# A change to a kernel

A Trainium2 kernel in raw Bass. Each change is traced through the code before it is run; then its result is given, and at the end why.

## The inputs

From the reference program:

~~~python
D_MODEL = 1024
BATCH = 1
SEQ = 256
DEPTH = 2
CHUNK = 64
HEAD_DIM = 64
ATT_HEADS = 8
ATT_KV_HEADS = 2
ATT_GROUP = ATT_HEADS // ATT_KV_HEADS
WINDOW = 128
WIN_CHUNKS = WINDOW // CHUNK
RET_HEADS = 4
RET_QK_DIM = 64
RET_V_DIM = 128
D_ATT = ATT_HEADS * HEAD_DIM
D_KV = ATT_KV_HEADS * HEAD_DIM
D_RQK = RET_HEADS * RET_QK_DIM
D_RET = RET_HEADS * RET_V_DIM
D_MIX = D_ATT + D_RET
D_IN = D_ATT + 2 * D_KV + 2 * D_RQK + 2 * D_RET
SPLIT_POINTS = [D_ATT, D_ATT + D_KV, D_ATT + 2 * D_KV, D_ATT + 2 * D_KV + D_RQK,
                D_ATT + 2 * D_KV + 2 * D_RQK, D_ATT + 2 * D_KV + 2 * D_RQK + D_RET]
N_BUCKETS = 32
MAX_DISTANCE = 128
D_FF = 2816
N_EXPERTS = 8
TOP_K = 2
N_DENSE = (DEPTH + 1) // 2
N_MOE = DEPTH // 2
EPS = 1e-6
NEG = -1e30
kernel_name = "hybrid_swa_sink_retention_moe_block"
f32 = jnp.float32
_drawn_inputs = setup_inputs
def setup_inputs(seed: int = 0) -> dict:
    key = jax.random.key(seed)
    ks = jax.random.split(key, 16)
    nrm = lambda k, shape, scale: jax.random.normal(k, shape, f32) * scale
    return {
        "x": nrm(ks[0], (BATCH, SEQ, D_MODEL), 1.0),
        "ln_mix": 1.0 + nrm(ks[1], (DEPTH, D_MODEL), 0.02),
        "w_in": nrm(ks[2], (DEPTH, D_MODEL, D_IN), D_MODEL ** -0.5),
        "w_out": nrm(ks[3], (DEPTH, D_MIX, D_MODEL), D_MIX ** -0.5),
        "rel_bias_table": nrm(ks[4], (N_BUCKETS, ATT_HEADS), 0.5),
        "sinks": nrm(ks[5], (DEPTH, ATT_HEADS), 1.0),
        "ln_ffn": 1.0 + nrm(ks[6], (DEPTH, D_MODEL), 0.02),
        "ffn_w_gate": nrm(ks[7], (N_DENSE, D_MODEL, D_FF), D_MODEL ** -0.5),
        "ffn_w_up": nrm(ks[8], (N_DENSE, D_MODEL, D_FF), D_MODEL ** -0.5),
        "ffn_w_down": nrm(ks[9], (N_DENSE, D_FF, D_MODEL), D_FF ** -0.5),
        "router_w": nrm(ks[10], (N_MOE, D_MODEL, N_EXPERTS), D_MODEL ** -0.5),
        "exp_w_gate": nrm(ks[11], (N_MOE, N_EXPERTS, D_MODEL, D_FF), D_MODEL ** -0.5),
        "exp_w_up": nrm(ks[12], (N_MOE, N_EXPERTS, D_MODEL, D_FF), D_MODEL ** -0.5),
        "exp_w_down": nrm(ks[13], (N_MOE, N_EXPERTS, D_FF, D_MODEL), D_FF ** -0.5),
        "ln_final": 1.0 + nrm(ks[14], (D_MODEL,), 0.02),
    }
def setup_inputs(seed=0):
    import zlib
    import numpy as np
    out = dict(_drawn_inputs(seed))
    spreads = {}
    factors = {'sinks': 3.158, 'ln_final': 2.878}
    for name, (base, spread) in spreads.items():
        noise = np.random.default_rng([zlib.crc32(name.encode()), seed]).standard_normal(out[name].shape)
        drawn = base * np.exp(spread * noise) if base else spread * noise
        out[name] = __import__('jax').numpy.asarray(drawn.astype(out[name].dtype))
    for name, factor in factors.items():
        out[name] = (out[name] * factor).astype(out[name].dtype)
    return out
~~~

## The kernel

This version passes the check below. Parts that the changes do not touch are left out, as marked.

~~~python
from contextlib import ExitStack
import numpy as np
import concourse.bass as bass
from concourse import mybir
F32 = mybir.dt.float32
F32R = mybir.dt.float32r
I32 = mybir.dt.int32
ALU = mybir.AluOpType
ACT = mybir.ActivationFunctionType
AX = mybir.AxisListType.X
P = 128
SEQ, D_MODEL, DEPTH = 256, 1024, 2
TT = SEQ // P
DK = D_MODEL // P
CHUNK, HEAD_DIM = 64, 64
NCH = SEQ // CHUNK
ATT_HEADS, KV_HEADS = 8, 2
PAIRS = ATT_HEADS // 2
RET_HEADS, RET_V = 4, 128
D_ATT = ATT_HEADS * HEAD_DIM
D_IN = 2304
COL_K, COL_V = 512, 640
COL_RQ, COL_RV, COL_RG = 768, 1280, 1792
N_BUCKETS, MAX_DISTANCE = 32, 128
D_FF = 2816
N_EXPERTS = 8
N_PAIRS = N_EXPERTS // 2
EPS = 1e-6
NEG = -1e30
REL = 192
UNIT = 2048
ALIGN = 128
PIECE = UNIT // 2
RING = 11
HIGHS, LOWS = 6, 3
IN_N = 256
IN_UNITS = D_IN // IN_N
OUT_UNITS = DK // 2
FC = 256
NJ = D_FF // FC
FT = D_FF // P
GU_UNITS = 2 * NJ
DOWN_UNITS = FT // 2
FFN_UNITS = GU_UNITS + DOWN_UNITS
FFN_PIECES = 2 * FFN_UNITS
GU_PIECES = 2 * GU_UNITS
MIX_UNITS = IN_UNITS + OUT_UNITS
MIX_PIECES = 2 * MIX_UNITS
FRONT_UNITS = 2 * MIX_UNITS + FFN_UNITS
FRONT_PIECES = 2 * FRONT_UNITS
IN_PIECES = 2 * IN_UNITS
E_CHUNKS = [(512 * c, 512) for c in range(5)] + [(2560, 256)]
NC = len(E_CHUNKS)
GATE_WHOLE = {7: (0, 1), 23: (2, 3), 35: (4,), 43: (5,)}
UP_WHOLE = {15: (0, 1), 31: (2, 3), 39: (4,), 43: (5,)}
TURNED = {17: 0, 18: 1, 33: 2, 34: 3, 41: 4, 45: 5}
PICK_TURN = 20
EARLY = 3
WARM_COPY, WARM_CHOICE, WARM_MARK = 2, 10, 5
START_BUSY, FIRST_BUSY = 8, 6
PROB_TURN, RET_TURN, ATT_OUT, RET_OUT, YR_TURN = 12, 13, 14, 17, 20
RET_SCORE = {15: (0, 1), 16: (2, 3)}
EXP_CHUNKS = {7: (0, 1), 8: (2, 3)}
SPREAD_BANKS = (4, 5, 6, 7)
C_ID, C_IOTA, C_TRI, C_ONE, C_DEC = 0, 128, 256, 384, 512
C_COS = C_DEC + RET_HEADS * 256
C_SIN = C_COS + TT * 64
C_RANK = C_SIN + TT * 64
C_ALL = C_RANK + TT * N_EXPERTS
CHOSEN = 1000.0
def constants():
    c = np.zeros((P, C_ALL), np.float32)
    n = np.arange(P)
    c[:, C_ID:C_ID + P] = np.eye(P)
    c[:, C_IOTA:C_IOTA + P] = CHOSEN + n[None, :]
    c[:, C_TRI:C_TRI + P] = n[:, None] < n[None, :]
    c[:, C_ONE:C_ONE + P] = 1.0
    diff = np.arange(256)[None, :] - n[:, None]
    for h in range(RET_HEADS):
        gamma = 1.0 - 2.0 ** (-5.0 - h)
        c[:, C_DEC + 256 * h:C_DEC + 256 * (h + 1)] = np.where(
            diff >= 0, np.exp(np.log(gamma) * np.maximum(diff, 0)), 0.0) / 8.0
    angle = (1.0 / (np.float32(10000.0) ** np.linspace(0, 1, 32, dtype=np.float32))).astype(np.float32)
    theta = (np.arange(SEQ, dtype=np.float32)[:, None] * np.repeat(angle, 2)[None, :]).astype(np.float32)
    sign = np.tile([-1.0, 1.0], 32)
    for t in range(TT):
        rows = theta[t * P:(t + 1) * P].astype(np.float64)
        c[:, C_COS + 64 * t:C_COS + 64 * (t + 1)] = np.cos(rows)
        c[:, C_SIN + 64 * t:C_SIN + 64 * (t + 1)] = np.sin(rows) * sign
        c[:, C_RANK + 8 * t:C_RANK + 8 * (t + 1)] = np.arange(8, 0, -1)
    return c
def bucket_rows():
    rel = np.arange(REL) - 127
    half = N_BUCKETS // 2
    exact = half // 2
    dist = np.abs(rel)
    ratio = np.log(np.maximum(dist, 1).astype(np.float32) / np.float32(exact)).astype(np.float32)
    large = exact + (ratio / np.float32(np.log(MAX_DISTANCE / exact)) * np.float32(half - exact)).astype(np.int32)
    bucket = np.where(rel > 0, half, 0) + np.where(dist < exact, dist, np.minimum(large, half - 1))
    return (np.arange(N_BUCKETS)[:, None] == bucket[None, :]).astype(np.float32)
class Chain:
    def __init__(self, eng, sem):
        self.eng, self.sem, self.n = eng, sem, 0
# ... lines 104 to 107 left out
    def also(self, ins):
        self.n += 1
        ins.then_inc(self.sem, 1)
def trunk(nc, x, ln_mix, w_in, w_out, rel_bias_table, sinks, ln_ffn, ffn_w_gate, ffn_w_up, ffn_w_down,
          router_w, exp_w_gate, exp_w_up, exp_w_down, ln_final, consts, buckets, out):
    with ExitStack() as ctx:
        def sb(name, shape, dt=F32):
            return ctx.enter_context(nc.sbuf_tensor(name, shape, dt))
        def sem(name):
            return ctx.enter_context(nc.semaphore(name))
        gain_col = sb("gain_col", [P, 4 * DK])
        cst = sb("cst", [P, C_ALL])
        bias = sb("bias", [P, PAIRS, 128])
        rstd = sb("rstd", [P, 3, 2])
# ... lines 122 to 134 left out
        esink = sb("esink", [P, 16])
        rden = sb("rden", [P, 16])
        posx = sb("posx", [P, TT, 16])
        gatex = sb("gatex", [P, TT, 16])
        rstd_e = sb("rstd_e", [P, 2])
        table_first = sb("table_first", [P, 1])
        passes_i = sb("passes_i", [P, 1], I32)
        rw_sb = sb("rw_sb", [P, DK, N_EXPERTS])
# ... lines 143 to 149 left out
        x_sb = sb("x_sb", [P, TT, D_MODEL])
# ... lines 151 to 154 left out
        def at(name, offset, shape, dt=F32):
            return nc.alloc_sbuf_tensor_at(name, shape, dt, offset=base_of + offset)
# ... lines 157 to 189 left out
        hid_e = at("hid_e", 30720, [P, 2, 512])
        pick = at("pick", 47104, [P, TT, 2 * P], F32R)
        xg_lo = at("xg_lo", 38912, [P, TT, D_MODEL], F32R)
        oe_hi = at("oe_hi", 30720, [P, D_MODEL], F32R)
        oe_lo = at("oe_lo", 34816, [P, D_MODEL], F32R)
        psum = ctx.enter_context(nc.psum_tensor("psum", [P, 8, 512], F32))
        def bank(b):
            return psum[:, b, :]
        def turned(n, k):
# ... lines 199 to 203 left out
        def proj_bank(layer, u, t):
            return 4 + (2 * u + t + 2 * layer) % 4
        def gate_chunk(c):
            b, col = (c % 2, 0) if c < 5 else (1, 0)
            return psum[:, b, col:col + E_CHUNKS[c][1]]
        def up_chunk(c):
            b, col = (2 + c % 2, 0) if c < 5 else (1, 256)
            return psum[:, b, col:col + E_CHUNKS[c][1]]
# ... lines 212 to 219 left out
        iota = cst[:, C_IOTA:C_IOTA + P]
        tri = cst[:, C_TRI:C_TRI + P]
        ones = cst[:, C_ONE:C_ONE + P]
        skew = nc.dram_tensor("skew", [ATT_HEADS, 64, REL], F32, kind="Internal").ap()
        first_landed = sem("first_landed")
        raw_landed = [sem(f"raw_landed{s}") for s in range(RING)]
        hi_made = sem("hi_made")
        lo_vec = sem("lo_vec")
        piece_used = sem("piece_used")
# ... lines 229 to 238 left out
        rstd_made = sem("rstd_made")
# ... lines 240 to 251 left out
        x_added = sem("x_added")
# ... lines 253 to 257 left out
        e_gate, e_hid = sem("e_gate"), sem("e_hid")
        e_turned, e_hi, e_lo = sem("e_turned"), sem("e_hi"), sem("e_lo")
        picked, gathered, g_hi, g_lo = sem("picked"), sem("gathered"), sem("g_hi"), sem("g_lo")
        pick_turned, put_ready = sem("pick_turned"), sem("put_ready")
        down_half = sem("down_half")
        oe_hi_made, oe_lo_made, spread = sem("oe_hi_made"), sem("oe_lo_made"), sem("spread")
        rstd_gathered, rstd_e_made = sem("rstd_gathered"), sem("rstd_e_made")
        out_made0, out_made1, out_written = sem("out_made0"), sem("out_made1"), sem("out_written")
        zeros_made = sem("zeros_made")
        vec_links, pool_links = sem("vec_links"), sem("pool_links")
        front = []
        for layer in range(DEPTH):
# ... lines 270 to 274 left out
        def landed_by(kind):
            return 32 if kind == "gu" else 16
        front_landed, front_total = [], [0] * RING
        for u, (kind, _, _) in enumerate(front):
# ... lines 279 to 287 left out
        def high_slot(p):
            return w_hi[:, (p - FRONT_PIECES) % HIGHS, :]
        def low_slot(p):
            return w_lo[:, (p - FRONT_PIECES) % LOWS, :]
        def raw_piece(slot, half):
            return raw[:, slot, half * PIECE:(half + 1) * PIECE]
# ... lines 294 to 311 left out
        def high_part_e(act, i, q):
            if q >= FFN_PIECES:
                return
            slot = e_slot[q // 2]
            if q % 2 == 0:
                act.wait_ge(raw_landed[slot], e_total[slot] * i + (front_total[slot] + e_landed[q // 2]))
            act.wait_ge(piece_used, FFN_PIECES * i + (FRONT_PIECES + q - HIGHS + 1))
            nc.scalar.activation(w_hi[:, q % HIGHS, :], raw_piece(slot, q % 2), ACT.Copy).then_inc(hi_made, 1)
        def low_part_e(eng, i, q):
            if q >= FFN_PIECES:
                return
            eng.wait_ge(hi_made, FFN_PIECES * i + (FRONT_PIECES + q + 1))
            eng.wait_ge(piece_used, FFN_PIECES * i + (FRONT_PIECES + q - LOWS + 1))
            eng.tensor_tensor(w_lo[:, q % LOWS, :], raw_piece(e_slot[q // 2], q % 2),
                              w_hi[:, q % HIGHS, :].bitcast(F32), ALU.subtract).then_inc(lo_vec, 1)
# ... lines 327 to 415 left out
        def _(pool):
            pool.dma_start(sink_all[:], sinks.rearrange("l h -> (l h)").partition_broadcast(P)).then_inc(sinks_landed, 16)
            def rope(layer, part):
                u = 3 + part
                pool.wait_ge(proj_act, IN_UNITS * layer + u + 1)
                pool.wait_ge(proj_vec, IN_UNITS * layer + u + 1)
                if part == 0:
                    pool.wait_ge(qk_turned, layer + 1)
                    pool.wait_ge(c_landed, 16)
                for t in range(TT):
                    src = proj[:, t, u * IN_N:(u + 1) * IN_N].rearrange("p (h d) -> p h d", d=64)
                    dst = proj[:, t, part * IN_N:(part + 1) * IN_N].rearrange("p (h d) -> p h d", d=64)
                    tmp = rope_tmp[:, t * IN_N:(t + 1) * IN_N].rearrange("p (h d) -> p h d", d=64)
                    cos = cst[:, C_COS + 64 * t:C_COS + 64 * (t + 1)].unsqueeze(1).to_broadcast([P, 4, 64])
                    sin = cst[:, C_SIN + 64 * t:C_SIN + 64 * (t + 1)].unsqueeze(1).to_broadcast([P, 4, 64])
                    pool.tensor_tensor(dst, src, cos, ALU.mult).then_inc(pool_links, 1)
                    pool.tensor_tensor(tmp[:, :, 0::2], src[:, :, 1::2], sin[:, :, 0::2], ALU.mult).then_inc(pool_links, 1)
                    pool.tensor_tensor(tmp[:, :, 1::2], src[:, :, 0::2], sin[:, :, 1::2], ALU.mult).then_inc(pool_links, 1)
                    done = TT * (2 * layer + part) + t + 1
                    pool.wait_ge(pool_links, 3 * done)
                    pool.tensor_tensor(dst, dst, tmp, ALU.add).then_inc(roped, 1)
                    pool.wait_ge(roped, done)
            first = 0
            for layer in range(DEPTH):
                for s in range(MIX_PIECES):
                    if layer == 0 and s == 3:
                        pool.dma_start(rw_sb[:], router_w[0].rearrange("(k p) e -> p k e", p=P)).then_inc(rw_landed, 16)
                    if s == 5:
                        pool.wait_ge(skew_written, 16)
                        pool.wait_ge(piece_used, first + 1)
                        pool.memset(score[:, 0, :, 0:64], NEG).then_inc(pad_ready, 1)
                    if s == 7:
                        rope(layer, 0)
                    if s == 9:
                        rope(layer, 1)
                    if layer == 1 and s == RET_OUT:
                        pool.wait_ge(att_done, 2)
                        pool.dma_start(gain[:], ln_ffn[1].partition_broadcast(P)).then_inc(gain_landed, 16)
                first += MIX_PIECES + FFN_PIECES
            pool.wait_ge(xg_made, TT)
            pool.dma_start(gain_last, ln_final.partition_broadcast(P)).then_inc(gain_landed, 16)
            pool.wait_ge(route_ready, 1)
            n = pool.value_load(passes_i[0:1, 0:1], min_val=1, max_val=2)
            pool.wait_ge(gain_landed, 32)
            pool.wait_ge(x_added, n * (4 * N_EXPERTS) + 11)
            pool.tensor_tensor(xg[:, 0, :], x_sb[:, 0, :], gain_last, ALU.mult).then_inc(xg_made, 1)
        @block.scalar
        def _(act):
# ... lines 464 to 612 left out
            def gather_high(v, b):
                act.wait_ge(gathered, 4 * v + (b + 1))
                nc.scalar.activation(aT_hi[:, 2 * b:2 * b + 2, :], bank(b).rearrange("p (k t) -> p k t", k=2), ACT.Copy).then_inc(g_hi, 1)
            act.wait_ge(route_ready, 1)
            n_pass = act.value_load(passes_i[0:1, 0:1], min_val=1, max_val=2)
            def output_high(o, last=False, o_pass=0):
                for b in range(2):
                    if last and b == 0:
                        act.wait_ge(down_half, o_pass + 1)
                    else:
                        act.wait_ge(piece_used, FFN_PIECES * o + (FRONT_PIECES + FFN_PIECES))
                    nc.scalar.activation(oe_hi[:, 512 * b:512 * (b + 1)], bank(6 + b), ACT.Copy).then_inc(oe_hi_made, 1)
            def act_expert(r, e):
                i, v, j = N_EXPERTS * r + e, N_PAIRS * r + e // 2, e % 2
                for q in range(EARLY if e == 0 else 0, HIGHS):
                    if e == 0 and q == EARLY:
                        for b in range(4):
                            gather_high(v, b)
                    if e > 0 and j == 0 and q in (2, 3):
                        gather_high(v, q)
                    if e > 0 and q == HIGHS - 1:
                        output_high(i - 1)
                    high_part_e(act, i, q)
                for q in range(FFN_PIECES):
                    for c in GATE_WHOLE.get(q, ()):
                        act.wait_ge(piece_used, FFN_PIECES * i + (FRONT_PIECES + q + 1))
                        if c == 0:
                            act.wait_ge(rstd_e_made, v + 1)
                        if c >= 2:
                            act.wait_ge(e_turned, NC * i + (c - 1))
                        nc.scalar.activation(hid_e[:, c % 2, 0:E_CHUNKS[c][1]], gate_chunk(c), ACT.Silu, scale=rstd_e[:, j:j + 1]).then_inc(e_gate, 1)
                    if q in TURNED:
                        c = TURNED[q]
                        act.wait_ge(e_turned, NC * i + (c + 1))
                        col, width = E_CHUNKS[c]
                        nc.scalar.activation(heT_hi[:, col // P:(col + width) // P, :],
                                             psum[:, 4 + c % 2, 0:width].rearrange("p (k t) -> p k t", t=P), ACT.Copy).then_inc(e_hi, 1)
                    if q == PICK_TURN:
                        act.wait_ge(pick_turned, i + 1)
                        nc.scalar.activation(put[:], psum[:, 6, 0:TT * P], ACT.Copy).then_inc(put_ready, 1)
                    if j == 1 and e < N_EXPERTS - 1 and q in (57, 59):
                        gather_high(v + 1, (q - 57) // 2)
                    high_part_e(act, i, q + HIGHS)
            with act.Fori(0, n_pass) as r:
                with act.If(r > 0):
                    for q in range(EARLY):
                        high_part_e(act, N_EXPERTS * r, q)
                with act.Else():
                    pass
                for e in range(N_EXPERTS):
                    act_expert(r, e)
                output_high(N_EXPERTS * r + N_EXPERTS - 1, True, r)
            nc.scalar.activation(table_first[:], rstd[:, 0, 0:1], ACT.Sqrt)
            for half in range(2):
                for t in range(TT):
                    cols = slice(512 * half, 512 * (half + 1))
                    act.wait_ge(x_added, n_pass * (4 * N_EXPERTS) + (9 + 2 * half + t))
                    nc.scalar.activation(squares[:, t, cols], x_sb[:, t, cols], ACT.Square,
                                         accum_out=ssum_end[:, half, t:t + 1]).then_inc(squared, 1)
            act.wait_ge(var_made, 5)
# ... lines 673 to 677 left out
        def _(dve):
# ... lines 679 to 860 left out
            def wide(c):
                return c.unsqueeze(2).to_broadcast([P, TT, N_EXPERTS])
# ... lines 863 to 882 left out
            def mark_slots(i):
                for t in range(TT):
                    for j in range(2):
                        slot = posx[:, t, i + j:i + j + 1] if isinstance(i, int) else posx[:, t, bass.ds(i + j, 1)]
                        dve.tensor_scalar(pick[:, t, j * P:(j + 1) * P], iota, slot, None, ALU.is_equal).then_inc(picked, 1)
            def gather_low(v, b):
                dve.wait_ge(g_hi, 4 * v + (b + 1))
                dve.tensor_tensor(aT_lo[:, 2 * b:2 * b + 2, :], bank(b).rearrange("p (k t) -> p k t", k=2),
                                  aT_hi[:, 2 * b:2 * b + 2, :].bitcast(F32), ALU.subtract).then_inc(g_lo, 1)
            def rstd_low(v):
                dve.wait_ge(rstd_gathered, v + 1)
                dve.tensor_copy(rstd_e[:], psum[:, 5, 300:302]).then_inc(rstd_e_made, 1)
            def output_low(o):
                for b in range(2):
                    dve.wait_ge(oe_hi_made, 2 * o + (b + 1))
                    cols = slice(512 * b, 512 * (b + 1))
                    dve.tensor_tensor(oe_lo[:, cols], bank(6 + b), oe_hi[:, cols].bitcast(F32), ALU.subtract).then_inc(oe_lo_made, 1)
            def add_output(o):
                dve.wait_ge(x_added, 4 * o + 12)
                for half in range(2):
                    for t in range(TT):
                        dve.wait_ge(spread, 4 * o + (2 * half + t + 1))
                        xs = x_sb[:, t, 512 * half:512 * (half + 1)]
                        dve.scalar_tensor_tensor(out=xs, in0=bank(SPREAD_BANKS[2 * t + half]), scalar=gatex[:, t, bass.ds(o, 1)], in1=xs,
                                                 op0=ALU.mult, op1=ALU.add).then_inc(x_added, 1)
            mark_slots(0)
            link(dve.tensor_scalar(passes_f[:], passes_f[:], float(P), 1.0, ALU.is_gt, ALU.add))
# ... lines 910 to 921 left out
            link(dve.tensor_tensor(part2, e2, part1, ALU.mult))
            link.also(dve.tensor_tensor(gates, hot1, wide(part1), ALU.mult))
            link(dve.tensor_tensor(tmp, hot2, wide(part2), ALU.mult))
            for r in range(2):
                link.also(dve.tensor_tensor(gatex[:, :, 8 * r:8 * r + 8], gates, tmp, ALU.add))
            dve.wait_ge(route_ready, 1)
            n_pass = dve.value_load(passes_i[0:1, 0:1], min_val=1, max_val=2)
            def vec_expert(r, e):
                i, v, j = N_EXPERTS * r + e, N_PAIRS * r + e // 2, e % 2
                for q in range(1 if e == 0 else 0, LOWS):
                    low_part_e(dve, i, q)
                if j == 0:
                    rstd_low(v)
                if e > 0:
                    output_low(i - 1)
                for q in range(FFN_PIECES):
                    if e > 0 and q == 3:
                        add_output(i - 1)
                    for c in UP_WHOLE.get(q, ()):
                        dve.wait_ge(piece_used, FFN_PIECES * i + (FRONT_PIECES + q + 1))
                        dve.wait_ge(e_gate, NC * i + (c + 1))
                        part = hid_e[:, c % 2, 0:E_CHUNKS[c][1]]
                        dve.scalar_tensor_tensor(out=part, in0=up_chunk(c), scalar=rstd_e[:, j:j + 1], in1=part,
                                                 op0=ALU.mult, op1=ALU.mult).then_inc(e_hid, 1)
                    if q in TURNED:
                        c = TURNED[q]
                        dve.wait_ge(e_hi, NC * i + (c + 1))
                        col, width = E_CHUNKS[c]
                        cols = slice(col // P, (col + width) // P)
                        dve.tensor_tensor(heT_lo[:, cols, :], psum[:, 4 + c % 2, 0:width].rearrange("p (k t) -> p k t", t=P),
                                          heT_hi[:, cols, :].bitcast(F32), ALU.subtract).then_inc(e_lo, 1)
                    if j == 1 and e < N_EXPERTS - 1 and q == 48:
                        dve.wait_ge(pick_turned, i + 1)
                        mark_slots(i + 1)
                    if j == 1 and e < N_EXPERTS - 1 and q in (58, 60):
                        gather_low(v + 1, (q - 58) // 2)
                    low_part_e(dve, i, q + LOWS)
                    if j == 0 and q < 2:
                        gather_low(v, 2 + q)
            with dve.Fori(0, n_pass) as r:
                with dve.If(r > 0):
                    dve.wait_ge(pick_turned, N_EXPERTS * r)
                    mark_slots(N_EXPERTS * r)
                    for b in range(2):
                        gather_low(N_PAIRS * r, b)
                    low_part_e(dve, N_EXPERTS * r, 0)
                with dve.Else():
                    pass
                for e in range(N_EXPERTS):
                    vec_expert(r, e)
                output_low(N_EXPERTS * r + N_EXPERTS - 1)
                add_output(N_EXPERTS * r + N_EXPERTS - 1)
            dve.wait_ge(x_added, n_pass * (4 * N_EXPERTS) + 12)
            dve.wait_ge(gain_landed, 32)
            dve.wait_ge(squared, 4 * TT + 4)
            link(dve.tensor_tensor(ssum[:], ssum_end[:, 0, :], ssum_end[:, 1, :], ALU.add))
# ... lines 978 to 986 left out
        def _(pe):
            def turn(dst, src):
                return pe.matmul(dst, src, ident, is_transpose=True, start=True, stop=True, skip_group_check=True)
            def mm(dst, a, b, start, stop):
                return pe.matmul(dst, a, b, start=start, stop=stop, skip_group_check=True)
# ... lines 992 to 1006 left out
            def piece(p, products, i=None, each=False, tiles=None):
                r = p if i is not None else p - FRONT_PIECES
                high, low = w_hi[:, r % HIGHS, :], w_lo[:, r % LOWS, :]
                if i is None:
                    pe.wait_ge(hi_made, p + 1)
                else:
                    pe.wait_ge(hi_made, FFN_PIECES * i + (FRONT_PIECES + p + 1))
                for n, (dst, hi, lo, cols, start, stop) in enumerate(products):
                    if tiles:
                        pe.wait_ge(h_hi, tiles[n])
                        pe.wait_ge(h_lo, tiles[n])
                    mm(dst, hi, high[:, cols], start, False)
                    mm(dst, lo, high[:, cols], False, False)
                if i is None:
                    pe.wait_ge(lo_vec, p + 1)
                else:
                    pe.wait_ge(lo_vec, FFN_PIECES * i + (FRONT_PIECES + p + 1))
                for n, (dst, hi, lo, cols, start, stop) in enumerate(products):
                    ins = mm(dst, hi, low[:, cols], False, stop)
                    if each and n < len(products) - 1:
                        ins.then_inc(product_out, 1)
                ins.then_inc(piece_used, 1)
# ... lines 1029 to 1225 left out
            def gather(count):
                pe.wait_ge(picked, count)
                for part, t in ((0, 0), (0, 1), (1, 0), (1, 1)):
                    if part == 1:
                        pe.wait_ge(xg_lo_made, t + 1)
                    for k in range(DK):
                        dst = psum[:, k // 2, (k % 2) * SEQ:(k % 2 + 1) * SEQ]
                        tokens = (xg_lo if part else xg_hi)[:, t, k * P:(k + 1) * P]
                        first_one, last_one = part == t == k % 2 == 0, part == t == k % 2 == 1
                        ins = mm(dst, tokens, pick[:, t, :], first_one, last_one)
                        if last_one:
                            ins.then_inc(gathered, 1)
                for j in range(2):
                    for t in range(TT):
                        ins = mm(psum[:, 5, 300 + j:301 + j], pick[:, t, j * P:(j + 1) * P].bitcast(F32), rstd[:, 2, t:t + 1], j == t == 0,
                                 j == t == 1)
                ins.then_inc(rstd_gathered, 1)
            def spread_out(o, v):
                pe.wait_ge(rstd_e_made, v + 1)
                for half in range(2):
                    for t in range(TT):
                        if t == 0:
                            pe.wait_ge(oe_hi_made, 2 * o + (half + 1))
                            pe.wait_ge(oe_lo_made, 2 * o + (half + 1))
                        cols = slice(512 * half, 512 * (half + 1))
                        b = SPREAD_BANKS[2 * t + half]
                        mm(bank(b), put[:, t * P:(t + 1) * P], oe_hi[:, cols], True, False)
                        mm(bank(b), put[:, t * P:(t + 1) * P], oe_lo[:, cols], False, True).then_inc(spread, 1)
            pe.wait_ge(rstd_made, 4)
            pe.wait_ge(xg_hi_made, TT)
            gather(4)
            pe.wait_ge(route_ready, 1)
# ... lines 1258 to 1275 left out
            def tensor_expert(r, e):
                i, v, j = N_EXPERTS * r + e, N_PAIRS * r + e // 2, e % 2
                mine = slice(j * P, (j + 1) * P)
                for q in range(FFN_PIECES):
# ... lines 1280 to 1292 left out
                        piece(q, prods, i=i)
                    else:
                        ft = q - GU_PIECES
                        if ft == 0:
                            pe.wait_ge(put_ready, i + 1)
                        if ft % 4 == 0:
                            pe.wait_ge(e_hi, NC * i + (ft // 4 + 1))
                            pe.wait_ge(e_lo, NC * i + (ft // 4 + 1))
                        prods = []
                        for half in range(2):
                            prods.append((bank(6 + half), heT_hi[:, ft, :], heT_lo[:, ft, :],
                                          slice(512 * half, 512 * (half + 1)), ft == 0, ft == FT - 1))
                        piece(q, prods, i=i)
                    if e > 0 and q == 3:
                        spread_out(i - 1, v)
                    if q in TURNED:
                        c = TURNED[q]
                        pe.wait_ge(e_hid, NC * i + (c + 1))
                        if c == 0:
                            pe.wait_ge(x_added, 4 * i + 12)
                        if c >= 2:
                            pe.wait_ge(e_hi, NC * i + (c - 1))
                            pe.wait_ge(e_lo, NC * i + (c - 1))
                        for k in range(E_CHUNKS[c][1] // P):
                            ins = turn(psum[:, 4 + c % 2, k * P:(k + 1) * P], hid_e[:, c % 2, k * P:(k + 1) * P])
                        ins.then_inc(e_turned, 1)
                    if q == PICK_TURN:
                        for t in range(TT):
                            ins = turn(psum[:, 6, t * P:(t + 1) * P], pick[:, t, mine].bitcast(F32))
                        ins.then_inc(pick_turned, 1)
# ... lines 1323 to 1325 left out
                        gather(4 * v + 8)
            with pe.Fori(0, n_pass) as r:
                with pe.If(r > 0):
                    pe.wait_ge(x_added, (4 * N_EXPERTS) * r + 12)
                    gather(4 * N_PAIRS * r + 4)
                with pe.Else():
                    pass
                for e in range(N_EXPERTS):
                    tensor_expert(r, e)
                spread_out(N_EXPERTS * r + N_EXPERTS - 1, N_PAIRS * r + N_PAIRS - 1)
_INS = ["x", "ln_mix", "w_in", "w_out", "rel_bias_table", "sinks", "ln_ffn", "ffn_w_gate", "ffn_w_up", "ffn_w_down",
        "router_w", "exp_w_gate", "exp_w_up", "exp_w_down", "ln_final"]
def kernel(**inputs):
    import concourse.bacc as bacc
    from concourse.bass_utils import run_bass_kernel_spmd
    nc = bacc.Bacc("TRN2", target_bir_lowering=False, num_devices=1)
    arrays = {f"in_{name}": np.ascontiguousarray(inputs[name]) for name in _INS}
    arrays["const_tables"] = constants()
    arrays["const_buckets"] = bucket_rows()
    args = [nc.dram_tensor(name, a.shape, mybir.dt.from_np(a.dtype), kind="ExternalInput").ap() for name, a in arrays.items()]
    out = nc.dram_tensor("out", (1, SEQ, D_MODEL), F32, kind="ExternalOutput").ap()
    trunk(nc, *args, out)
    r = run_bass_kernel_spmd(nc, [arrays], core_ids=[0])
    return r.results[0]["out"]
~~~

## The check

Each version is built for the chip and then run in the instruction-level simulator with its race detector on. The run must end, and the outputs must be finite and agree with the reference within bounds. A version can fail by a data race, a semaphore race, a deadlock, NaN or inf, wrong values, a read of memory that it has not written, or a refusal by the build. The simulator fills memory that was never written with NaN and refuses most reads of bytes that still belong to an earlier tile.

## Change 1, to the kernel above

~~~diff
--- before.py
+++ after.py
@@ -5,6 +5,7 @@
 F32 = mybir.dt.float32
 F32R = mybir.dt.float32r
 I32 = mybir.dt.int32
+U32 = mybir.dt.uint32
 ALU = mybir.AluOpType
 ACT = mybir.ActivationFunctionType
 AX = mybir.AxisListType.X
@@ -66,8 +67,13 @@
 C_COS = C_DEC + RET_HEADS * 256
 C_SIN = C_COS + TT * 64
 C_RANK = C_SIN + TT * 64
-C_ALL = C_RANK + TT * N_EXPERTS
+C_ROW = C_RANK + TT * N_EXPERTS
+C_ALL = C_ROW + TT
 CHOSEN = 1000.0
+ROWS = 2 * SEQ
+NO_ROW = 4096.0
+LAST = N_EXPERTS - 1
+BACK = {10: 0, 18: 1, 26: 2, 34: 3}
 def constants():
     c = np.zeros((P, C_ALL), np.float32)
     n = np.arange(P)
@@ -88,6 +94,7 @@
         c[:, C_COS + 64 * t:C_COS + 64 * (t + 1)] = np.cos(rows)
         c[:, C_SIN + 64 * t:C_SIN + 64 * (t + 1)] = np.sin(rows) * sign
         c[:, C_RANK + 8 * t:C_RANK + 8 * (t + 1)] = np.arange(8, 0, -1)
+        c[:, C_ROW + t] = t * P + n - NO_ROW
     return c
 def bucket_rows():
     rel = np.arange(REL) - 127
@@ -109,7 +116,7 @@
         self.n += 1
         ins.then_inc(self.sem, 1)
 def trunk(nc, x, ln_mix, w_in, w_out, rel_bias_table, sinks, ln_ffn, ffn_w_gate, ffn_w_up, ffn_w_down,
-          router_w, exp_w_gate, exp_w_up, exp_w_down, ln_final, consts, buckets, out):
+          router_w, exp_w_gate, exp_w_up, exp_w_down, ln_final, consts, buckets, zeros, out):
     with ExitStack() as ctx:
         def sb(name, shape, dt=F32):
             return ctx.enter_context(nc.sbuf_tensor(name, shape, dt))
@@ -135,8 +142,10 @@
         esink = sb("esink", [P, 16])
         rden = sb("rden", [P, 16])
         posx = sb("posx", [P, TT, 16])
-        gatex = sb("gatex", [P, TT, 16])
-        rstd_e = sb("rstd_e", [P, 2])
+        info = sb("info", [P, TT, N_EXPERTS, 3])
+        info_e = sb("info_e", [P, 2, 2, 3])
+        row_f = sb("row_f", [P, 2, 2])
+        row_e = sb("row_e", [P, 2, 2], U32)
         table_first = sb("table_first", [P, 1])
         passes_i = sb("passes_i", [P, 1], I32)
         rw_sb = sb("rw_sb", [P, DK, N_EXPERTS])
@@ -192,6 +201,8 @@
         xg_lo = at("xg_lo", 38912, [P, TT, D_MODEL], F32R)
         oe_hi = at("oe_hi", 30720, [P, D_MODEL], F32R)
         oe_lo = at("oe_lo", 34816, [P, D_MODEL], F32R)
+        oe = at("oe", 34816, [P, D_MODEL])
+        back = at("back", 34816, [P, D_MODEL])
         psum = ctx.enter_context(nc.psum_tensor("psum", [P, 8, 512], F32))
         def bank(b):
             return psum[:, b, :]
@@ -220,6 +231,7 @@
         iota = cst[:, C_IOTA:C_IOTA + P]
         tri = cst[:, C_TRI:C_TRI + P]
         ones = cst[:, C_ONE:C_ONE + P]
+        scratch = nc.dram_tensor("scratch", [2 * ROWS, D_MODEL], F32, kind="Internal").ap()
         skew = nc.dram_tensor("skew", [ATT_HEADS, 64, REL], F32, kind="Internal").ap()
         first_landed = sem("first_landed")
         raw_landed = [sem(f"raw_landed{s}") for s in range(RING)]
@@ -260,6 +272,8 @@
         picked, gathered, g_hi, g_lo = sem("picked"), sem("gathered"), sem("g_hi"), sem("g_lo")
         pick_turned, put_ready = sem("pick_turned"), sem("put_ready")
         down_half = sem("down_half")
+        info_ready, row_made, oe_made, scattered = sem("info_ready"), sem("row_made"), sem("oe_made"), sem("scattered")
+        scratch_cleared, back_landed, back_added = sem("scratch_cleared"), sem("back_landed"), sem("back_added")
         oe_hi_made, oe_lo_made, spread = sem("oe_hi_made"), sem("oe_lo_made"), sem("spread")
         rstd_gathered, rstd_e_made = sem("rstd_gathered"), sem("rstd_e_made")
         out_made0, out_made1, out_written = sem("out_made0"), sem("out_made1"), sem("out_written")
@@ -438,6 +452,9 @@
             first = 0
             for layer in range(DEPTH):
                 for s in range(MIX_PIECES):
+                    if layer == 0 and s == 5:
+                        for r in range(2):
+                            pool.dma_start(scratch[r * ROWS:(r + 1) * ROWS, :], zeros).then_inc(scratch_cleared, 16)
                     if layer == 0 and s == 3:
                         pool.dma_start(rw_sb[:], router_w[0].rearrange("(k p) e -> p k e", p=P)).then_inc(rw_landed, 16)
                     if s == 5:
@@ -456,8 +473,27 @@
             pool.dma_start(gain_last, ln_final.partition_broadcast(P)).then_inc(gain_landed, 16)
             pool.wait_ge(route_ready, 1)
             n = pool.value_load(passes_i[0:1, 0:1], min_val=1, max_val=2)
+            pool.wait_ge(scratch_cleared, 32)
+            rows = scratch.rearrange("(m p) d -> m p d", p=P)
+            def scatter_pass(r):
+                for e in range(LAST):
+                    v, j = e // 2, e % 2
+                    pool.wait_ge(rstd_e_made, N_PAIRS * r + v + 1)
+                    pool.wait_ge(oe_made, 2 * LAST * r + (2 * e + 2))
+                    pool.indirect_dma_start(scratch, bass.IndirectOffsetOnAxis(ap=row_e[:, v % 2, j:j + 1], axis=0), oe[:], None,
+                                            bounds_check=2 * ROWS - 1, oob_is_err=False).then_inc(scattered, 16)
+                pool.wait_ge(scattered, 16 * LAST * r + 16 * LAST)
+                for m in range(4):
+                    if m > 0:
+                        pool.wait_ge(back_added, 4 * r + m)
+                    pool.dma_start(back[:], rows[4 * r + m, :, :]).then_inc(back_landed, 16)
+            scatter_pass(0)
+            with pool.If(n > 1):
+                scatter_pass(1)
+            with pool.Else():
+                pass
             pool.wait_ge(gain_landed, 32)
-            pool.wait_ge(x_added, n * (4 * N_EXPERTS) + 11)
+            pool.wait_ge(x_added, n * 4 + 11)
             pool.tensor_tensor(xg[:, 0, :], x_sb[:, 0, :], gain_last, ALU.mult).then_inc(xg_made, 1)
         @block.scalar
         def _(act):
@@ -615,12 +651,20 @@
                 nc.scalar.activation(aT_hi[:, 2 * b:2 * b + 2, :], bank(b).rearrange("p (k t) -> p k t", k=2), ACT.Copy).then_inc(g_hi, 1)
             act.wait_ge(route_ready, 1)
             n_pass = act.value_load(passes_i[0:1, 0:1], min_val=1, max_val=2)
-            def output_high(o, last=False, o_pass=0):
+            def output_scaled(r, e):
+                v, j = e // 2, e % 2
+                act.wait_ge(piece_used, FFN_PIECES * (N_EXPERTS * r + e) + (FRONT_PIECES + FFN_PIECES))
+                if e > 0:
+                    act.wait_ge(scattered, 16 * LAST * r + 16 * e)
                 for b in range(2):
-                    if last and b == 0:
-                        act.wait_ge(down_half, o_pass + 1)
+                    nc.scalar.activation(oe[:, 512 * b:512 * (b + 1)], bank(6 + b), ACT.Copy,
+                                         scale=info_e[:, v % 2, j, 1:2]).then_inc(oe_made, 1)
+            def output_high(r):
+                for b in range(2):
+                    if b == 0:
+                        act.wait_ge(down_half, r + 1)
                     else:
-                        act.wait_ge(piece_used, FFN_PIECES * o + (FRONT_PIECES + FFN_PIECES))
+                        act.wait_ge(piece_used, FFN_PIECES * N_EXPERTS * r + (FRONT_PIECES + FFN_PIECES * N_EXPERTS))
                     nc.scalar.activation(oe_hi[:, 512 * b:512 * (b + 1)], bank(6 + b), ACT.Copy).then_inc(oe_hi_made, 1)
             def act_expert(r, e):
                 i, v, j = N_EXPERTS * r + e, N_PAIRS * r + e // 2, e % 2
@@ -631,7 +675,7 @@
                     if e > 0 and j == 0 and q in (2, 3):
                         gather_high(v, q)
                     if e > 0 and q == HIGHS - 1:
-                        output_high(i - 1)
+                        output_scaled(r, e - 1)
                     high_part_e(act, i, q)
                 for q in range(FFN_PIECES):
                     for c in GATE_WHOLE.get(q, ()):
@@ -640,33 +684,35 @@
                             act.wait_ge(rstd_e_made, v + 1)
                         if c >= 2:
                             act.wait_ge(e_turned, NC * i + (c - 1))
-                        nc.scalar.activation(hid_e[:, c % 2, 0:E_CHUNKS[c][1]], gate_chunk(c), ACT.Silu, scale=rstd_e[:, j:j + 1]).then_inc(e_gate, 1)
+                        nc.scalar.activation(hid_e[:, c % 2, 0:E_CHUNKS[c][1]], gate_chunk(c), ACT.Silu, scale=info_e[:, e // 2 % 2, j, 0:1]).then_inc(e_gate, 1)
                     if q in TURNED:
                         c = TURNED[q]
                         act.wait_ge(e_turned, NC * i + (c + 1))
                         col, width = E_CHUNKS[c]
                         nc.scalar.activation(heT_hi[:, col // P:(col + width) // P, :],
                                              psum[:, 4 + c % 2, 0:width].rearrange("p (k t) -> p k t", t=P), ACT.Copy).then_inc(e_hi, 1)
-                    if q == PICK_TURN:
-                        act.wait_ge(pick_turned, i + 1)
+                    if e == LAST and q == PICK_TURN:
+                        act.wait_ge(pick_turned, r + 1)
                         nc.scalar.activation(put[:], psum[:, 6, 0:TT * P], ACT.Copy).then_inc(put_ready, 1)
                     if j == 1 and e < N_EXPERTS - 1 and q in (57, 59):
                         gather_high(v + 1, (q - 57) // 2)
                     high_part_e(act, i, q + HIGHS)
             with act.Fori(0, n_pass) as r:
                 with act.If(r > 0):
+                    act.wait_ge(scattered, 16 * LAST * r)
+                    act.wait_ge(spread, 4 * r)
                     for q in range(EARLY):
                         high_part_e(act, N_EXPERTS * r, q)
                 with act.Else():
                     pass
                 for e in range(N_EXPERTS):
                     act_expert(r, e)
-                output_high(N_EXPERTS * r + N_EXPERTS - 1, True, r)
+                output_high(r)
             nc.scalar.activation(table_first[:], rstd[:, 0, 0:1], ACT.Sqrt)
             for half in range(2):
                 for t in range(TT):
                     cols = slice(512 * half, 512 * (half + 1))
-                    act.wait_ge(x_added, n_pass * (4 * N_EXPERTS) + (9 + 2 * half + t))
+                    act.wait_ge(x_added, n_pass * 4 + (9 + 2 * half + t))
                     nc.scalar.activation(squares[:, t, cols], x_sb[:, t, cols], ACT.Square,
                                          accum_out=ssum_end[:, half, t:t + 1]).then_inc(squared, 1)
             act.wait_ge(var_made, 5)
@@ -889,21 +935,28 @@
                 dve.wait_ge(g_hi, 4 * v + (b + 1))
                 dve.tensor_tensor(aT_lo[:, 2 * b:2 * b + 2, :], bank(b).rearrange("p (k t) -> p k t", k=2),
                                   aT_hi[:, 2 * b:2 * b + 2, :].bitcast(F32), ALU.subtract).then_inc(g_lo, 1)
-            def rstd_low(v):
+            def slot_info(v, odd):
                 dve.wait_ge(rstd_gathered, v + 1)
-                dve.tensor_copy(rstd_e[:], psum[:, 5, 300:302]).then_inc(rstd_e_made, 1)
-            def output_low(o):
+                dve.tensor_copy(info_e[:, odd, :, :], psum[:, 5, 300:306].rearrange("p (j n) -> p j n", j=2)).then_inc(row_made, 1)
+                dve.tensor_scalar(row_f[:, odd, :], psum[:, 5, 302:306:3], NO_ROW, None, ALU.add).then_inc(row_made, 1)
+                dve.wait_ge(row_made, 2 * v + 2)
+                dve.tensor_copy(row_e[:, odd, :], row_f[:, odd, :]).then_inc(rstd_e_made, 1)
+            def output_low(r):
                 for b in range(2):
-                    dve.wait_ge(oe_hi_made, 2 * o + (b + 1))
+                    dve.wait_ge(oe_hi_made, 2 * r + (b + 1))
                     cols = slice(512 * b, 512 * (b + 1))
                     dve.tensor_tensor(oe_lo[:, cols], bank(6 + b), oe_hi[:, cols].bitcast(F32), ALU.subtract).then_inc(oe_lo_made, 1)
-            def add_output(o):
-                dve.wait_ge(x_added, 4 * o + 12)
+            def add_back(r, m):
+                dve.wait_ge(back_landed, 64 * r + 16 * (m + 1))
+                xs = x_sb[:, m % 2, :]
+                dve.tensor_tensor(xs, back[:], xs, ALU.add).then_inc(back_added, 1)
+            def add_output(r):
+                dve.wait_ge(back_added, 4 * r + 4)
                 for half in range(2):
                     for t in range(TT):
-                        dve.wait_ge(spread, 4 * o + (2 * half + t + 1))
+                        dve.wait_ge(spread, 4 * r + (2 * half + t + 1))
                         xs = x_sb[:, t, 512 * half:512 * (half + 1)]
-                        dve.scalar_tensor_tensor(out=xs, in0=bank(SPREAD_BANKS[2 * t + half]), scalar=gatex[:, t, bass.ds(o, 1)], in1=xs,
+                        dve.scalar_tensor_tensor(out=xs, in0=bank(SPREAD_BANKS[2 * t + half]), scalar=info[:, t, LAST, 1:2], in1=xs,
                                                  op0=ALU.mult, op1=ALU.add).then_inc(x_added, 1)
             mark_slots(0)
             link(dve.tensor_scalar(passes_f[:], passes_f[:], float(P), 1.0, ALU.is_gt, ALU.add))
@@ -922,26 +975,29 @@
             link(dve.tensor_tensor(part2, e2, part1, ALU.mult))
             link.also(dve.tensor_tensor(gates, hot1, wide(part1), ALU.mult))
             link(dve.tensor_tensor(tmp, hot2, wide(part2), ALU.mult))
-            for r in range(2):
-                link.also(dve.tensor_tensor(gatex[:, :, 8 * r:8 * r + 8], gates, tmp, ALU.add))
+            link.also(dve.tensor_tensor(info[:, :, :, 1], gates, tmp, ALU.add))
+            for t in range(TT):
+                step = link if t == TT - 1 else link.also
+                step(dve.tensor_scalar(rest[:, t, :], mask[:, t, :], cst[:, C_ROW + t:C_ROW + t + 1], None, ALU.mult))
+            link.also(dve.scalar_tensor_tensor(out=info[:, :, :, 2], in0=hot2, scalar=float(SEQ), in1=rest, op0=ALU.mult, op1=ALU.add))
+            link(dve.tensor_copy(info[:, :, :, 0], wide(rstd[:, 2, :])))
+            dve.tensor_copy(table_first[:], info[:, 0, 0, 0:1]).then_inc(info_ready, 1)
             dve.wait_ge(route_ready, 1)
             n_pass = dve.value_load(passes_i[0:1, 0:1], min_val=1, max_val=2)
             def vec_expert(r, e):
                 i, v, j = N_EXPERTS * r + e, N_PAIRS * r + e // 2, e % 2
                 for q in range(1 if e == 0 else 0, LOWS):
                     low_part_e(dve, i, q)
-                if j == 0:
-                    rstd_low(v)
-                if e > 0:
-                    output_low(i - 1)
                 for q in range(FFN_PIECES):
-                    if e > 0 and q == 3:
-                        add_output(i - 1)
+                    if j == 0 and q == 3:
+                        slot_info(v, e // 2 % 2)
+                    if e == LAST and q in BACK:
+                        add_back(r, BACK[q])
                     for c in UP_WHOLE.get(q, ()):
                         dve.wait_ge(piece_used, FFN_PIECES * i + (FRONT_PIECES + q + 1))
                         dve.wait_ge(e_gate, NC * i + (c + 1))
                         part = hid_e[:, c % 2, 0:E_CHUNKS[c][1]]
-                        dve.scalar_tensor_tensor(out=part, in0=up_chunk(c), scalar=rstd_e[:, j:j + 1], in1=part,
+                        dve.scalar_tensor_tensor(out=part, in0=up_chunk(c), scalar=info_e[:, e // 2 % 2, j, 0:1], in1=part,
                                                  op0=ALU.mult, op1=ALU.mult).then_inc(e_hid, 1)
                     if q in TURNED:
                         c = TURNED[q]
@@ -951,7 +1007,6 @@
                         dve.tensor_tensor(heT_lo[:, cols, :], psum[:, 4 + c % 2, 0:width].rearrange("p (k t) -> p k t", t=P),
                                           heT_hi[:, cols, :].bitcast(F32), ALU.subtract).then_inc(e_lo, 1)
                     if j == 1 and e < N_EXPERTS - 1 and q == 48:
-                        dve.wait_ge(pick_turned, i + 1)
                         mark_slots(i + 1)
                     if j == 1 and e < N_EXPERTS - 1 and q in (58, 60):
                         gather_low(v + 1, (q - 58) // 2)
@@ -960,7 +1015,8 @@
                         gather_low(v, 2 + q)
             with dve.Fori(0, n_pass) as r:
                 with dve.If(r > 0):
-                    dve.wait_ge(pick_turned, N_EXPERTS * r)
+                    dve.wait_ge(pick_turned, r)
+                    dve.tensor_scalar(info[:, :, :, 2], info[:, :, :, 2], float(ROWS), None, ALU.add).then_inc(info_ready, 1)
                     mark_slots(N_EXPERTS * r)
                     for b in range(2):
                         gather_low(N_PAIRS * r, b)
@@ -969,9 +1025,9 @@
                     pass
                 for e in range(N_EXPERTS):
                     vec_expert(r, e)
-                output_low(N_EXPERTS * r + N_EXPERTS - 1)
-                add_output(N_EXPERTS * r + N_EXPERTS - 1)
-            dve.wait_ge(x_added, n_pass * (4 * N_EXPERTS) + 12)
+                output_low(r)
+                add_output(r)
+            dve.wait_ge(x_added, n_pass * 4 + 12)
             dve.wait_ge(gain_landed, 32)
             dve.wait_ge(squared, 4 * TT + 4)
             link(dve.tensor_tensor(ssum[:], ssum_end[:, 0, :], ssum_end[:, 1, :], ALU.add))
@@ -1235,13 +1291,14 @@
                         ins = mm(dst, tokens, pick[:, t, :], first_one, last_one)
                         if last_one:
                             ins.then_inc(gathered, 1)
+            def gather_info(r, e):
+                pe.wait_ge(info_ready, r + 1)
                 for j in range(2):
                     for t in range(TT):
-                        ins = mm(psum[:, 5, 300 + j:301 + j], pick[:, t, j * P:(j + 1) * P].bitcast(F32), rstd[:, 2, t:t + 1], j == t == 0,
-                                 j == t == 1)
+                        ins = mm(psum[:, 5, 300 + 3 * j:303 + 3 * j], pick[:, t, j * P:(j + 1) * P].bitcast(F32), info[:, t, e + j, :],
+                                 j == t == 0, j == t == 1)
                 ins.then_inc(rstd_gathered, 1)
-            def spread_out(o, v):
-                pe.wait_ge(rstd_e_made, v + 1)
+            def spread_out(o):
                 for half in range(2):
                     for t in range(TT):
                         if t == 0:
@@ -1251,7 +1308,6 @@
                         b = SPREAD_BANKS[2 * t + half]
                         mm(bank(b), put[:, t * P:(t + 1) * P], oe_hi[:, cols], True, False)
                         mm(bank(b), put[:, t * P:(t + 1) * P], oe_lo[:, cols], False, True).then_inc(spread, 1)
-            pe.wait_ge(rstd_made, 4)
             pe.wait_ge(xg_hi_made, TT)
             gather(4)
             pe.wait_ge(route_ready, 1)
@@ -1293,8 +1349,10 @@
                         piece(q, prods, i=i)
                     else:
                         ft = q - GU_PIECES
-                        if ft == 0:
-                            pe.wait_ge(put_ready, i + 1)
+                        if ft == 0 and e == LAST:
+                            pe.wait_ge(put_ready, r + 1)
+                        elif ft == 0 and e > 0:
+                            pe.wait_ge(oe_made, 2 * LAST * r + 2 * e)
                         if ft % 4 == 0:
                             pe.wait_ge(e_hi, NC * i + (ft // 4 + 1))
                             pe.wait_ge(e_lo, NC * i + (ft // 4 + 1))
@@ -1303,20 +1361,23 @@
                             prods.append((bank(6 + half), heT_hi[:, ft, :], heT_lo[:, ft, :],
                                           slice(512 * half, 512 * (half + 1)), ft == 0, ft == FT - 1))
                         piece(q, prods, i=i)
-                    if e > 0 and q == 3:
-                        spread_out(i - 1, v)
+                    if j == 0 and q == 1:
+                        gather_info(r, e)
                     if q in TURNED:
                         c = TURNED[q]
                         pe.wait_ge(e_hid, NC * i + (c + 1))
-                        if c == 0:
-                            pe.wait_ge(x_added, 4 * i + 12)
+                        if c == 0 and e == 0:
+                            pe.wait_ge(x_added, 4 * r + 12)
+                        if c in (0, 1) and j == 0:
+                            pe.wait_ge(rstd_e_made, v + 1)
                         if c >= 2:
                             pe.wait_ge(e_hi, NC * i + (c - 1))
                             pe.wait_ge(e_lo, NC * i + (c - 1))
                         for k in range(E_CHUNKS[c][1] // P):
                             ins = turn(psum[:, 4 + c % 2, k * P:(k + 1) * P], hid_e[:, c % 2, k * P:(k + 1) * P])
                         ins.then_inc(e_turned, 1)
-                    if q == PICK_TURN:
+                    if e == LAST and q == PICK_TURN:
+                        pe.wait_ge(oe_made, 2 * LAST * r + 2 * LAST)
                         for t in range(TT):
                             ins = turn(psum[:, 6, t * P:(t + 1) * P], pick[:, t, mine].bitcast(F32))
                         ins.then_inc(pick_turned, 1)
@@ -1326,13 +1387,13 @@
                         gather(4 * v + 8)
             with pe.Fori(0, n_pass) as r:
                 with pe.If(r > 0):
-                    pe.wait_ge(x_added, (4 * N_EXPERTS) * r + 12)
+                    pe.wait_ge(x_added, 4 * r + 12)
                     gather(4 * N_PAIRS * r + 4)
                 with pe.Else():
                     pass
                 for e in range(N_EXPERTS):
                     tensor_expert(r, e)
-                spread_out(N_EXPERTS * r + N_EXPERTS - 1, N_PAIRS * r + N_PAIRS - 1)
+                spread_out(r)
 _INS = ["x", "ln_mix", "w_in", "w_out", "rel_bias_table", "sinks", "ln_ffn", "ffn_w_gate", "ffn_w_up", "ffn_w_down",
         "router_w", "exp_w_gate", "exp_w_up", "exp_w_down", "ln_final"]
 def kernel(**inputs):
@@ -1342,6 +1403,7 @@
     arrays = {f"in_{name}": np.ascontiguousarray(inputs[name]) for name in _INS}
     arrays["const_tables"] = constants()
     arrays["const_buckets"] = bucket_rows()
+    arrays["const_zeros"] = np.zeros((ROWS, D_MODEL), np.float32)
     args = [nc.dram_tensor(name, a.shape, mybir.dt.from_np(a.dtype), kind="ExternalInput").ap() for name, a in arrays.items()]
     out = nc.dram_tensor("out", (1, SEQ, D_MODEL), F32, kind="ExternalOutput").ap()
     trunk(nc, *args, out)
~~~

### Trace

1. Hunks in order.
- Constants: `C_ROW` adds two columns to `cst`; `ROWS` = 512, `NO_ROW` = 4096, `LAST` = 7, `BACK`; `const_zeros` becomes an input.
- SBUF: `gatex` and `rstd_e` go; `info`, `info_e`, `row_f`, `row_e` come. `oe` and `back` alias `oe_lo` at 34816.
- DRAM `scratch` [1024, 1024]; seven new semaphores.
- Pool: clears scratch, scatters seven experts a pass, loads four blocks back, waits `x_added` at `n * 4 + 11`.
- ACT: `output_scaled` for experts 0..6, `output_high` once a pass, one `put` a pass, waits at pass start.
- DVE: `slot_info`, `add_back`, per-pass `output_low` and `add_output`, the `info` build; two `pick_turned` waits change.
- PE: `gather_info` at q 1 of even experts (bank 5, columns 300:306), `spread_out` once a pass, new waits on `oe_made` and `rstd_e_made`.

2. Row numbers. `rest` becomes mask times (token − 4096); the next line adds 256 for the second choice. A one-hot `pick` column carries that through the matmul, and `NO_ROW` brings back token or token + 256. In pass 1 `info[:, :, :, 2]` gains 512, giving 512..1023. An empty slot has a zero `pick` column, so its row is 4096, above `bounds_check=2 * ROWS - 1` = 1023, and is dropped with `oob_is_err=False`. Slice `302:306:3` names 302 and 305, the third values of j = 0 and 1. Different experts hit different rows since a token's two choices have separate halves, so no index repeats. The definitions of `mask`, `rest` and `hot2` are left out.

3. Are `gather_info`'s sums right in one bank? The first matmul alone has `start`; the Trainium skill's PSUM page says that it clears the bits of the whole bank, so j = 1, t = 0 overwrites and t = 1 adds. All of `info` is written: fields 1, 2 and 0, then `info_ready`. Pass 1 waits for 2, met by the increment under `If(r > 0)`. The removed `rstd_made` wait on PE is replaced by a dependency through DVE's copy of `rstd[:, 2, :]`. Values agree.

4. Bank 5 neighbours. Before q 1 of an expert the last user is chunk 5 of the previous one (4 + 5 % 2 = 5); PE waited `e_hi` and `e_lo` up to 6 at ft = 20. For pass 1, `x_added` 16 covers the spread read. After it, DVE reads at q 3, and PE's next bank 5 write, chunk 1 at q 18, follows `if c in (0, 1) and j == 0: pe.wait_ge(rstd_e_made, v + 1)`. Gate and up pieces use banks 0 to 3. No collision.

5. Can DVE and PE hang at q 1 to 3? DVE's loop trips q = 0, 1, 2 ask `piece_used` for pieces 0, 1, 2. Pieces 0 to 2 need low parts 0 to 2, made before the loop (part 0 of a pass earlier, in the pass-1 branch and, for pass 0, on unseen lines). PE's `gather_info` needs only `info_ready`. At q 3 DVE finds `rstd_gathered`; ACT first needs `rstd_e_made` at q 7. No cycle.

6. Double buffers. `slot_info(v + 2)` overwrites `row_e` and `info_e` of pair v. For v = 0: scatter 1 must be over before expert 4. `output_scaled(r, 2)` waits `scattered` 32 (scatters 0 and 1), its `oe_made` reaches 6, and PE's expert 3 waits `oe_made` 2·3 = 6 before its down phase. PE reaches `gather_info` of expert 4 afterwards, and DVE waits for it. ACT's scale read for expert 1 is earlier still. In pass 1 pair 0 follows pair 2 in slot 0, closed likewise; `row_made` is 2v + 2 with global v. Ordered.

7. `oe` and the scatter. Expert e's copy waits `scattered` 112r + 16e, so only one scatter is in flight, and the increments cannot mix. Pool waits `oe_made` 14r + 2e + 2 and `rstd_e_made`. For e = 0 in pass 1 ACT waited `scattered` 112 and `spread` 4. `put` is also protected by that `spread` wait. The Trainium skill states that a DMA's data has landed only at the full 16; each wait asks for it.

8. `back` over `oe`. Block 0 is loaded after `scattered` 112r + 112. Blocks 1 to 3 wait `back_added` 4r + m. DVE adds at q 10, 18, 26, 34 of expert 7, waiting 64r + 16(m + 1). Block 2 updates the same `x_sb` as block 0: is that read after write ordered? Block 2's load waited `back_added` 2, and DVE waits for that load, so yes. DVE then writes `oe_lo` after its last `back` read, and `add_output` waits `back_added` 4r + 4. Pass 1's scatter comes after `oe_made`, which came after `spread`, after `oe_lo`, after the last load.

9. Does DVE stopping at q 10 of expert 7 stop scatter 6? Scatter 6 needs `output_scaled(r, 6)`, which ACT issues before expert 7's loop; it needs expert 6's pieces and scatter 5. Neither needs DVE past q 10. No deadlock.

10. Banks 6 and 7. Experts 1 to 6 wait `oe_made` 14r + 2e before the down phase, covering both halves of expert e − 1. Expert 7 waits `oe_made` 14r + 14 before the `pick` turn in bank 6, and `put_ready` before the down phase. Expert 0 follows `x_added` 4r + 12. `spread_out` writes bank 6 after half 0's `oe_lo_made`, and bank 7 after half 1's. Closed. `down_half`'s increment is left out.

11. The dropped wait before `mark_slots(i + 1)` at q 48. The old `pick` is read by `gather` and `gather_info`, both before the pieces of expert i; DVE waited `piece_used` for q 43. At a pass end it waits `pick_turned` r, which is now one a pass, after which the row offset is added; pass 0's last `gather_info` read precedes that. Safe.

12. Counts: twelve `x_added` precede the experts and four follow each pass. ACT's first square waits 4n + 9 (4(n − 1) + 13), Pool 4n + 11, the third add, which finishes t = 0. DVE waits 4n + 12. These match.

13. `oe` addresses: 34816 + 4096 = 38912, the start of `xg_lo`; `hid_e` ends at 34816. `oe_hi` overlays `hid_e` only after `down_half` and, in the next pass, `spread`. The arena is unchanged in size; other growth is a few hundred bytes.

14. Operands. `slot_info` reads one PSUM tensor per instruction, which VectorE allows; ScalarE takes a [P, 1] SBUF scale; Pool touches DRAM and SBUF only, and the skill gives indirect DMA to GpSimd. `scratch` is fully zeroed, and `pool.wait_ge(scratch_cleared, 32)` precedes every scatter, so unscattered rows read as zero.

15. `dve.tensor_copy(table_first[:], ...)` writes a tile that ACT also writes. The printed Sqrt write comes after the experts, so it follows DVE's. An earlier ACT write on unseen lines cannot be judged.

16. Forecast: no printed line gives a fault. The riskiest access is the `back` load over `oe`, closed by `pool.wait_ge(scattered, 16 * LAST * r + 16 * LAST)`. Remaining doubt rests on `table_first` and on the left-out router tiles. The version should pass.

Verdict before the run: it passes the check (chance of passing: 75 in 100).

### Result

The version passed the check. It also gave the right result on a Trainium2 chip.

## Why change 1 passed

A near version deadlocked:

~~~text
DeadlockException: Deadlock detected!
simulate(): machine quiescent with 11 timeline(s) still parked — deadlock:
  Core 0: DVE waits for an instruction of its own.
  The program has branches, so an instruction said to be still to come may never run.
  Core 0: DVE is stuck at I-5665 (TensorCopy, kernel.py:942): vec_links (Sem217) is 86 and must be >= 87. DVE I-5558 (TensorScalarPtr, kernel.py:1018) adds 1 on each pass of its loop, and DVE is stuck in that loop at I-5665; 13 more instructions would add to it.
[cut]
~~~

From that version to this one:

~~~diff
--- before.py
+++ after.py
@@ -273,5 +273,5 @@
         pick_turned, put_ready = sem("pick_turned"), sem("put_ready")
         down_half = sem("down_half")
-        info_ready, oe_made, scattered = sem("info_ready"), sem("oe_made"), sem("scattered")
+        info_ready, row_made, oe_made, scattered = sem("info_ready"), sem("row_made"), sem("oe_made"), sem("scattered")
         scratch_cleared, back_landed, back_added = sem("scratch_cleared"), sem("back_landed"), sem("back_added")
         oe_hi_made, oe_lo_made, spread = sem("oe_hi_made"), sem("oe_lo_made"), sem("spread")
@@ -938,6 +938,7 @@
             def slot_info(v, odd):
                 dve.wait_ge(rstd_gathered, v + 1)
-                link.also(dve.tensor_copy(info_e[:, odd, :, :], psum[:, 5, 300:306].rearrange("p (j n) -> p j n", j=2)))
-                link(dve.tensor_scalar(row_f[:, odd, :], psum[:, 5, 302:306:3], NO_ROW, None, ALU.add))
+                dve.tensor_copy(info_e[:, odd, :, :], psum[:, 5, 300:306].rearrange("p (j n) -> p j n", j=2)).then_inc(row_made, 1)
+                dve.tensor_scalar(row_f[:, odd, :], psum[:, 5, 302:306:3], NO_ROW, None, ALU.add).then_inc(row_made, 1)
+                dve.wait_ge(row_made, 2 * v + 2)
                 dve.tensor_copy(row_e[:, odd, :], row_f[:, odd, :]).then_inc(rstd_e_made, 1)
             def output_low(r):
@@ -1016,6 +1017,5 @@
                 with dve.If(r > 0):
                     dve.wait_ge(pick_turned, r)
-                    link(dve.tensor_scalar(info[:, :, :, 2], info[:, :, :, 2], float(ROWS), None, ALU.add))
-                    dve.tensor_copy(table_first[:], info[:, 0, 0, 0:1]).then_inc(info_ready, 1)
+                    dve.tensor_scalar(info[:, :, :, 2], info[:, :, :, 2], float(ROWS), None, ALU.add).then_inc(info_ready, 1)
                     mark_slots(N_EXPERTS * r)
                     for b in range(2):
~~~

The likeliest place to break was `slot_info`, which is built inside `dve.Fori(0, n_pass)` after a branch that pass 0 skips. It needs `row_f` finished before `row_e` copies it. `dve.wait_ge(row_made, 2 * v + 2)` does that: `v` contains the runtime `r`, and each call adds exactly 2, so the count is 2, 4, 6, 8 in pass 0 and 10 to 16 in pass 1.

The near version used `link` there and in `If(r > 0)`. `Chain` keeps its count in Python (`self.n += 1` in `also`; `__call__` is left out). Building the branch raised that count by 1, but pass 0 never ran it. The message fits: the TensorCopy to `row_e` has `vec_links` at 86 and needs 87, and I-5558, the TensorScalarPtr on `info[:, :, :, 2]`, would have added the missing 1. DVE waits for its own skipped instruction. Even without the branch, a fixed count would not follow a second trip; that is not run.

In the passing version neither place touches `vec_links`, so later `link` counts stay true. The rule comes from the code and the message: a count fixed at build must not include an increment that a run may skip and still reach the wait.

The trace in hindsight. The forecast was right. Step 6 came nearest to the deciding line with "`row_made` is 2v + 2 with global v", but used it for slot reuse; step 5 tested for a hang at q 1 to 3 without setting that wait against the skipped branch. Neither explains why `link` would fail inside the loop. Step 16 named the `back` load as riskiest, while the near run broke at the `row_f` to `row_e` wait. Steps 2, 10 and 15 rested partly on left-out lines (`mask`, `rest` and `hot2`; the `down_half` increment; earlier `table_first` writes). The pass settles those doubts for the simulator, and the right result on the chip agrees. Step 4 left bank 5's earlier users in pass 0 unexamined.

To carry over. When instructions move into a runtime loop or a branch that may be skipped, check whether each wait's target is counted at build time or from the loop variable, and recount the semaphore for a first trip that skips the branch.
